# A change to a kernel

A Trainium2 kernel in Tile. Each change is traced through the code before it is run; then its result is given, and at the end why.

## The inputs

From the reference program:

~~~python
D_MODEL = 2048
BATCH = 1
SEQ = 256
DEPTH = 2
CHUNK = 64
PE_DIM = 256
EPS = 1e-6
RNN_WIDTH = 2048
RNN_BLOCKS = 16
RNN_BLOCK = 128
CONV_WIDTH = 4
LRU_C = 8.0
ATT_HEADS = 16
HEAD_DIM = 128
KV_HEADS = 4
ATT_WIDTH = 2048
KV_WIDTH = 512
IDX_HEADS = 16
IDX_DIM = 64
TOPK_MAX = 256
Q_BLOCK = 128
N_BUCKETS = 32
MAX_DISTANCE = 128
SG_CHUNK = 128
SG_GROUPS = 16
SG_GROUP = 128
SG_WIDTH = 2048
EVEN_SPLITS = (RNN_WIDTH, RNN_WIDTH, ATT_WIDTH, KV_WIDTH, KV_WIDTH, ATT_WIDTH, IDX_HEADS * IDX_DIM, IDX_DIM, IDX_HEADS)
EVEN_IN = 2 * RNN_WIDTH + 2 * ATT_WIDTH + 2 * KV_WIDTH + IDX_HEADS * IDX_DIM + IDX_DIM + IDX_HEADS
ODD_IN = 3 * SG_WIDTH
N_EVEN = (DEPTH + 1) // 2
N_ODD = DEPTH // 2
kernel_name = 'hybrid_rglru_dsa_sgu_trunk'
_first_inputs = setup_inputs
~~~

The reference program's inputs, by name, type and shape:

~~~text
x: float32 [1, 256, 2048]
p: float32 [2, 1, 256, 256]
norm_gain: float32 [2, 2048]
rel_bias: float32 [32, 16]
even_w_in: float32 [1, 2048, 10320]
conv_w: float32 [1, 4, 2048]
conv_b: float32 [1, 2048]
lru_w_r: float32 [1, 16, 128, 128]
lru_b_r: float32 [1, 16, 128]
lru_w_i: float32 [1, 16, 128, 128]
lru_b_i: float32 [1, 16, 128]
lru_lambda: float32 [1, 2048]
q_norm: float32 [1, 128]
k_norm: float32 [1, 128]
even_w_out: float32 [1, 4096, 2048]
odd_w_in: float32 [1, 2048, 6144]
sg_ln_g: float32 [1, 2048]
sg_ln_b: float32 [1, 2048]
sg_w_s: float32 [1, 16, 128, 128]
sg_b_s: float32 [1, 16, 128]
odd_w_out: float32 [1, 2048, 2048]
pe_w: float32 [2, 256, 2048]
pe_gate_norm: float32 [2, 2048]
pe_w_gate: float32 [2, 2048, 2048]
~~~

## The kernel

This version passes the check below. Parts that the changes do not touch are left out, as marked.

~~~python
from collections import deque
from contextlib import ExitStack
import concourse.bass as bass
import concourse.tile as tile
from concourse import mybir
from concourse._compat import with_exitstack
import concourse._compat as _compat
def _quiet(msg, *args, **kwargs):
    pass
_compat.warn_once_per_call_stack = _quiet
_compat.log.warn_once_per_call_stack = _quiet
bass.log.warn_once_per_call_stack = _quiet
F32 = mybir.dt.float32
F32R = mybir.dt.float32r
AF = mybir.ActivationFunctionType
OP = mybir.AluOpType
AX = mybir.AxisListType
PSUM = bass.MemoryType.PSUM
DRAM = bass.MemoryType.DRAM
T = 256
D = 2048
KT = 16
PAIRS = 8
H = 16
KV = 4
IH = 16
EPS = 1e-6
IDX_SCALE = (64 ** -0.5) * (16 ** -0.5)
NEG = -1e30
OUT_OF_RANGE = -3.0e38
TAKEN = -3.4e38
TAKEN_ABOVE = -3.39e38
GELU_C = 0.7978845608028654
GELU_A = 0.044715
C_NG = 0
C_PG = 32
C_CW = 64
C_CB = 128
C_BR = 144
C_BI = 160
C_LAM = 176
C_QN = 192
C_KN = 193
C_ALL = 194
N_BUCKET_COLS = 384
PAIRED = ('o',)
HALVES = ('g0', 'y', 'g1')
O_PAIRS = 2
LOADS_AHEAD = 5
AHEAD = 3
class Kept(list):
    pass
class Chunk:
    def __init__(self, ap, cols, mm, half=False):
        self.ap, self.cols, self.mm, self.half = ap, cols, mm, half
        self.prev = self.next = self.raw = self.hl = None
        self.spawn = []
    def follows(self, prev):
        self.prev = prev
        if prev is not None:
            prev.next = self
class Trunk:
    def __init__(self, ctx, tc, a):
        self.tc, self.nc, self.a = tc, tc.nc, a
        pool = lambda name, bufs, **k: ctx.enter_context(tc.tile_pool(name=name, bufs=bufs, **k))
        self.const = pool("const", 1)
        self.small = pool("small", 4)
        self.wraw = pool("wraw", 14)
        self.whl = pool("whl", 5)
        self.buf = pool("buf", 52)
        self.ps = pool("ps", 8, space=PSUM)
        self.dram = pool("dram", 1, space=DRAM)
        self.chunks = []
        self.bg = []
        self.n = 0
        self.done = set()
    def name(self, s):
        self.n += 1
        return f"{s}{self.n}"
    def t(self, shape=(128, 512), dt=F32, name="t"):
        return self.buf.tile(list(shape), dt, tag="b", name=self.name(name))
    def sm(self, shape, name="s"):
        return self.small.tile(shape, F32, tag="s" + "x".join(map(str, shape)), name=self.name(name))
    def kept(self, shape, name="c"):
        return self.const.tile(list(shape), F32, name=self.name(name))
    def pa(self, name="pa"):
        return self.ps.tile([128, 512], F32, tag="a", name=self.name(name))
    def pg(self, name="pg"):
        return self.ps.tile([128, 512], F32, tag="a", name=self.name(name))
    def spawn(self, gen, delay=0):
        self.bg.append([delay, gen])
    def advance(self):
        for e in list(self.bg):
            if e[0] > 0:
                e[0] -= 1
                continue
            try:
                step = next(e[1])
                e[0] = (step or 1) - 1
            except StopIteration:
                self.bg.remove(e)
    def until(self, *keys):
        while not all(k in self.done for k in keys):
            yield
    def wl(self):
        i = self.wnext
        self.wnext += 1
        return [self.a["w"][i, :, o:o + 1024] for o in (0, 1024)]
    def issue_load(self, j):
        c = self.chunks[j]
        if c.prev is None:
            c.raw = self.wraw.tile([128, 1024], F32, tag="raw", name=self.name("raw"))
            self.nc.sync.dma_start(c.raw[:, :c.cols], c.ap)
    def issue_split(self, j):
        nc = self.nc
        c = self.chunks[j]
        raw = c.raw[:, :c.cols]
        hi = self.whl.tile([128, 1024], F32R, tag="hi", name=self.name("hi"))
        lo = self.whl.tile([128, 1024], F32R, tag="lo", name=self.name("lo"))
        nc.scalar.activation(hi[:, :c.cols], raw, AF.Copy)
        self.last_lo = nc.vector.tensor_tensor(lo[:, :c.cols], raw, hi[:, :c.cols].bitcast(F32), op=OP.subtract)
        c.hl = (hi, lo)
        if c.next is not None:
            c.next.raw = c.raw
            nc.gpsimd.dma_start(c.raw, c.next.ap, accum_op=OP.add)
    def feed(self, j, ahead=AHEAD):
        while self.next_split < len(self.chunks) and self.next_split <= j + ahead:
            while self.next_load < len(self.chunks) and self.next_load <= self.next_split + LOADS_AHEAD:
                self.issue_load(self.next_load)
                self.next_load += 1
            self.issue_split(self.next_split)
            self.next_split += 1
    def unit(self, aps, acts, post, n=512, nk=KT, bank=None, order=None):
        st = {}
        bank = bank or self.pg
        order = order or list(range(nk // 2))
        def mm(c):
            def f(hi, lo):
                if c == order[0]:
                    st["ps"] = [bank(), bank()]
                xs = acts()
                for t in range(2):
                    ts = slice(t * 128, (t + 1) * 128)
                    ps = st["ps"][t][:, :n]
                    for k in range(2):
                        kt = c * 2 + k
                        xh, xl = xs[kt // 2]
                        wh, wl = hi[:, k * n:(k + 1) * n], lo[:, k * n:(k + 1) * n]
                        xh, xl = xh[:, kt % 2, ts], xl[:, kt % 2, ts]
                        self.nc.tensor.matmul(ps, xh, wh, start=(c == order[0] and k == 0), stop=False)
                        self.nc.tensor.matmul(ps, xh, wl, start=False, stop=False)
                        self.last_mm = self.nc.tensor.matmul(ps, xl, wh, start=False, stop=(c == order[-1] and k == 1))
                if c == order[-1]:
                    post(st["ps"])
            return f
        return [Chunk(aps[c], 2 * n, mm(c)) for c in order]
    def wunit(self, acts, post, order=None):
        return self.unit(sum((self.wl() for _ in range(4)), []), acts, post, order=order)
    def put(self, *lists):
        for x in lists:
            self.chunks += x
    def spair(self, p, acts, sums, post, order=(0, 1, 2, 3)):
        nc = self.nc
        blk = lambda b, c: self.a["w7"][p, b, c]
        st = {}
        x = lambda par, t: lambda j, i: acts()[j][i][:, par, t * 128:(t + 1) * 128]
        z = lambda n: lambda j, i: sums()[j][i][:, n]
        def first(b):
            if st.get(b) is None:
                st[b] = self.pg(b)
                return True
            return False
        def mm(b, a, c):
            def f(hi, lo):
                new = first(b)
                for k in range(2):
                    j = 2 * c + k
                    wh, wl = hi[:, k * 512:(k + 1) * 512], lo[:, k * 512:(k + 1) * 512]
                    ah, al = a(j, 0), a(j, 1)
                    nc.tensor.matmul(st[b], ah, wh, start=new and k == 0, stop=False, skip_group_check=True)
                    nc.tensor.matmul(st[b], al, wh, start=False, stop=False, skip_group_check=True)
                    self.last_mm = nc.tensor.matmul(st[b], ah, wl, start=False, stop=(c == order[3] and k == 1),
                                                    skip_group_check=True)
                if c == order[3]:
                    after[b].pop(0)()
            return f
        def z_p1():
            st["p1"] = self.t(name="p1")
            nc.scalar.activation(st["p1"], st["Z"], AF.Copy)
        def z_p2():
            st["c11"] = self.t(name="c11")
            nc.scalar.activation(st["c11"], st["Z"], AF.Copy)
        def v_p5():
            st["c22"] = self.t(name="c22")
            nc.vector.tensor_tensor(st["c22"], st["V"], st["p1"], op=OP.add)
        def u_p6():
            st["c12"] = self.t(name="c12")
            nc.vector.tensor_tensor(st["c12"], st["U"], st["p1"], op=OP.add)
        def v_p3():
            nc.vector.scalar_tensor_tensor(st["c12"], st["V"], -1.0, st["c12"], op0=OP.mult, op1=OP.subtract)
        def u_p7():
            nc.vector.scalar_tensor_tensor(st["c22"], st["U"], -1.0, st["c22"], op0=OP.mult, op1=OP.subtract)
            post[1](Kept([st["c12"], st["c22"]]))
        def u_p4():
            nc.vector.tensor_tensor(st["p1"], st["U"], st["p1"], op=OP.add)
            post[0](Kept([st["c11"], st["p1"]]))
        after = {"Z": [z_p1, z_p2], "V": [v_p5, v_p3], "U": [u_p6, u_p7, u_p4]}
        out, chains = [], {}
        for b, w, chain, a in (("Z", 0, 0, x(0, 0)), ("V", 1, 0, z(1)), ("Z", 2, 1, x(1, 0)), ("U", 3, 0, z(2)),
                               ("V", 3, 2, z(3)), ("U", 1, 2, z(0)), ("U", 2, 0, x(1, 1))):
            for i, c in enumerate(order):
                q = Chunk(blk(w, c), 1024, mm(b, a, c), half=i % 2 == 0)
                q.follows(chains.get((chain, c)))
                chains[chain, c] = q
                out.append(q)
        return out
    def half_pair(self, p, acts, sums, st, post):
        nc = self.nc
        x = lambda par, t: lambda j, i: acts()[j][i][:, par, t * 128:(t + 1) * 128]
        z = lambda n: lambda j, i: sums()[j][i][:, n]
        def mm(b, a, c, new, then):
            def f(hi, lo):
                if new and c == 0:
                    st[b] = self.pg(b)
                for k in range(2):
                    wh, wl = hi[:, k * 512:(k + 1) * 512], lo[:, k * 512:(k + 1) * 512]
                    ah, al = a(2 * c + k, 0), a(2 * c + k, 1)
                    nc.tensor.matmul(st[b], ah, wh, start=new and c == 0 and k == 0, stop=False, skip_group_check=True)
                    nc.tensor.matmul(st[b], al, wh, start=False, stop=False, skip_group_check=True)
                    self.last_mm = nc.tensor.matmul(st[b], ah, wl, start=False, stop=(c == 1 and k == 1),
                                                    skip_group_check=True)
                if c == 1:
                    then()
            return f
        def copy(o, b):
            def f():
                st[o] = self.t(name=o)
                nc.scalar.activation(st[o], st[b], AF.Copy)
            return f
        def add(o, b, q):
            def f():
                st[o] = self.t(name=o)
                nc.vector.tensor_tensor(st[o], st[b], st[q], op=OP.add)
            return f
        def neg(o, b):
            nc.vector.scalar_tensor_tensor(st[o], st[b], -1.0, st[o], op0=OP.mult, op1=OP.subtract)
        def p6():
            add("c12", "U", "c22")()
            neg("c12", "p3")
        def done(i, o0, o1):
            hs = st["h%d" % i]
            for h, o in zip(hs, (o0, o1)):
                nc.vector.tensor_tensor(h, h, st[o], op=OP.add)
            post[i](Kept(hs))
        def p7():
            neg("c22", "U")
            done(1, "c12", "c22")
        def p4():
            add("c21", "U", "p1")()
            done(0, "c11", "c21")
        out, chains = [], {}
        for b, w, chain, a, new, then in (
                ("Z", 0, 0, x(0, 0), True, copy("p1", "Z")), ("W", 3, 2, z(3), True, copy("p3", "W")),
                ("V", 1, 0, z(1), True, add("c22", "V", "p1")), ("Z", 2, 1, x(1, 0), False, copy("c11", "Z")),
                ("U", 3, 0, z(2), True, p6), ("U", 1, 2, z(0), False, p7), ("U", 2, 0, x(1, 1), False, p4)):
            for c in range(2):
                q = Chunk(self.a["w7h"][p, w, c], 1024, mm(b, a, c, new, then), half=c == 0)
                q.follows(chains.get((chain, c)))
                chains[chain, c] = q
                out.append(q)
        return out
    def half_stage(self, key, prev, acts, task, *args, before=None, lead=4, tail=3):
        pre = (lambda c: before(c)) if before else (lambda c: [])
        st = {}
        def rest(i):
            def f(ps):
                st["h%d" % i] = []
                for t in range(2):
                    h = self.t(name="h")
                    self.nc.scalar.activation(h, ps[t], AF.Copy)
                    st["h%d" % i].append(h)
            aps = [None] * 4 + self.wl() + self.wl()
            return self.unit(aps, acts, f, order=[4, 5, 6, 7])
        full = lambda c: pre(c) + self.wunit(acts, self.post(task, c, *args))
        cs = full(2) + rest(1) + rest(0) + full(3)
        ss = self.half_pair(HALVES.index(key), acts, lambda: self.ssum[key], st,
                            [self.post(task, c, *args) for c in (0, 1)])
        ss = ss[:10] + pre(1) + [None, None] + ss[10:12] + pre(0) + [None, None] + ss[12:]
        self.put(cs[:lead])
        cs = cs[lead:]
        n = len(ss) - ss.count(None)
        free = len(cs) - tail - ss.count(None)
        due = 0
        for q in ss:
            if q is None:
                self.chunks.append(cs.pop(0))
                continue
            self.chunks.append(q)
            due += free
            while due >= n:
                due -= n
                self.chunks.append(cs.pop(0))
        self.chunks += cs
    def zip(self, cs, pairs, tail=0, extra=((), ())):
        cs, ss = list(cs), []
        for i, p in enumerate(pairs):
            last = i + 1 == len(pairs)
            ss += p[0 if i == 0 else 4:20]
            ss += [None, *extra[0], *p[20:24], *extra[1]] if last and extra[0] else p[20:24]
            ss += ([None] * (2 if extra[1] else 3) if last else pairs[i + 1][:4]) + p[24:]
        n = len(ss) - ss.count(None)
        free = len(cs) - tail - ss.count(None)
        out, due = [], 0
        for q in ss:
            if q is None:
                out.append(cs.pop(0))
                continue
            out.append(q)
            due += free
            if due >= n:
                due -= n
                out.append(cs.pop(0))
        self.chunks += out + cs
    def sums(self, src, g):
        nc = self.nc
        xe = self.t([128, T], name="xe")
        nc.scalar.activation(xe, src[:, 0], AF.Copy, scale=g[0])
        a11, a21 = xe[:, 0:128], xe[:, 128:256]
        a12, a22 = src[:, 1, 0:128], src[:, 1, 128:256]
        s = self.t([128, 4, 128], name="s")
        nc.vector.scalar_tensor_tensor(s[:, 1], a22, g[1], a21, op0=OP.mult, op1=OP.subtract)
        nc.vector.tensor_tensor(s[:, 0], a11, a21, op=OP.subtract)
        nc.vector.scalar_tensor_tensor(s[:, 3], a12, g[1], a11, op0=OP.mult, op1=OP.subtract)
        nc.vector.scalar_tensor_tensor(s[:, 2], s[:, 1], -1.0, a11, op0=OP.mult, op1=OP.subtract)
        nc.vector.tensor_tensor(s[:, 3], s[:, 1], s[:, 3], op=OP.subtract)
        return s
    def split(self, src, gain=None, scale=None):
        nc = self.nc
        hi = self.t(src.shape, F32R, "xh")
        lo = self.t(src.shape, F32R, "xl")
        if gain is not None:
            for s in range(2):
                g = gain[:, s:s + 1]
                nc.scalar.activation(hi[:, s], src[:, s], AF.Copy, scale=g)
                nc.vector.scalar_tensor_tensor(lo[:, s], src[:, s], g, hi[:, s].bitcast(F32),
                                               op0=OP.mult, op1=OP.subtract)
        elif scale is not None:
            nc.scalar.activation(hi, src, AF.Copy, scale=scale)
            nc.vector.scalar_tensor_tensor(lo, src, scale, hi.bitcast(F32), op0=OP.mult, op1=OP.subtract)
        else:
            nc.scalar.activation(hi, src, AF.Copy)
            nc.vector.tensor_tensor(lo, src, hi.bitcast(F32), op=OP.subtract)
        return hi, lo
    def fm(self, a0, a1, name="fm"):
        pt = self.pa(name)
        with self.tc.issue_after(self.last_mm.ins):
            for k in range(2):
                for t, x in ((0, a0), (1, a1)):
                    self.nc.tensor.transpose(pt[:, k * T + t * 128:k * T + (t + 1) * 128],
                                             x[:, k * 128:(k + 1) * 128], self.ident)
        return pt.rearrange("p (a b) -> p a b", a=2)
    def rms(self, ss, key):
        nc = self.nc
        m = self.sm([128, 2])
        nc.vector.tensor_reduce(m, ss, axis=AX.X, op=OP.add)
        nc.vector.tensor_scalar(m, m, 1.0 / D, EPS, op0=OP.mult, op1=OP.add)
        r = self.kept([128, 4], "r" + key)
        nc.gpsimd.tensor_tensor(r[:, 0:2], m, self.mhalf[:, 0:2], op=OP.pow)
        nc.gpsimd.tensor_scalar(r[:, 2:4], r[:, 0:2], 0.5, None, op0=OP.mult)
        self.r[key] = r
        self.done.add("r" + key)
    def rt(self, key, t):
        return self.r[key][:, t:t + 1]
    def rth(self, key, t):
        return self.r[key][:, 2 + t:3 + t]
    def consts(self):
        nc, a = self.nc, self.a
        self.cols = self.kept([128, C_ALL], "cols")
        nc.sync.dma_start(self.cols, a["cols"])
        self.ident = self.kept([128, 128], "ident")
        nc.gpsimd.dma_start(self.ident, a["ident"])
        self.mhalf = self.kept([128, 8], "mhalf")
        nc.gpsimd.memset(self.mhalf, -0.5)
        warm = self.kept([128, 8], "warm")
        nc.scalar.activation(warm, self.mhalf, AF.Tanh)
        self.r = {}
    def bias_table(self):
        nc, a = self.nc, self.a
        rel = self.kept([32, H], "rel")
        nc.gpsimd.dma_start(rel, a["rel_bias"])
        oh = self.kept([32, N_BUCKET_COLS], "oh")
        nc.gpsimd.dma_start(oh, a["onehot"])
        yield 4
        ps = self.pa("bt")
        with self.tc.issue_after(self.last_mm.ins):
            nc.tensor.matmul(ps[:H, :N_BUCKET_COLS], rel, oh, start=True, stop=True)
        sb = self.kept([H, N_BUCKET_COLS], "bt")
        nc.scalar.activation(sb, ps[:H, :N_BUCKET_COLS], AF.Copy)
        bd = self.bias_d = self.dram.tile([H, 128, 512], F32, name="bias_d")
        yield
        nc.scalar.dma_start(bass.AP(tensor=bd.tensor, offset=bd.offset, ap=[[128 * 512, H], [513, 128], [1, 383]]),
                            sb[:, None, :383].to_broadcast([H, 128, 383]))
        self.done.add("bias")
    def lru_params(self):
        nc = self.nc
        lam = self.cols[:, C_LAM:C_LAM + 16]
        sm = lambda: self.kept([128, 16], "lp")
        ab, e, w, w2, acc, den = sm(), sm(), sm(), sm(), sm(), sm()
        self.sp2, self.spm4 = sm(), sm()
        self.hbr, self.hbi = sm(), sm()
        nc.vector.scalar_tensor_tensor(ab, lam, -1.0, lam, op0=OP.mult, op1=OP.max)
        nc.vector.tensor_scalar(self.hbr, self.cols[:, C_BR:C_BR + 16], 0.5, None, op0=OP.mult)
        nc.vector.tensor_scalar(self.hbi, self.cols[:, C_BI:C_BI + 16], 0.5, None, op0=OP.mult)
        nc.scalar.activation(e, ab, AF.Exp, scale=-1.0)
# ... lines 415 to 515 left out
    def evac(self, ps, key, name):
        out = []
        for t in range(2):
            x = ps[t] if isinstance(ps, Kept) else self.t(name=name)
            self.nc.scalar.activation(x, ps[t], AF.Copy, scale=self.rt(key, t))
            out.append(x)
        return out
    def head_sums(self, xs, ss):
        sq = self.t([128, 128], name="sq")
        for t in range(2):
            for h in range(4):
                x = xs[t][:, h * 128:(h + 1) * 128]
                self.nc.vector.scalar_tensor_tensor(sq, x, 1.0, x, op0=OP.mult, op1=OP.mult, accum_out=ss[:, t, h:h + 1])
    def flat(self, x):
        return x.rearrange("p a b -> p (a b)")
# ... lines 531 to 556 left out
    def v_task(self, ps):
        self.v = self.evac(ps, "x", "v")
        self.done.add("v")
        yield
    def q_task(self, g, ps):
        nc = self.nc
        qs = self.evac(ps, "x", "q")
# ... lines 564 to 578 left out
        for p in range(2):
            self.spawn(self.head_pair(g, p, qT[p]), 0)
            yield 5
    def head_pair(self, g, p, qT):
# ... lines 583 to 600 left out
        yield
        parts = ((0, 256, 1), (256, 384, 0))
        mx = self.sm([128, 4])
        sm = self.sm([128, 4])
        for h in range(2):
            l = self.t([128, 384], name="L")
            for i, (c0, c1, t) in enumerate(parts):
                x = 2 * i + h
                nc.vector.scalar_tensor_tensor(l[:, c0:c1], lg[h][:, c0:c1], self.rq[g][:, t, 2 * p + h:2 * p + h + 1],
                                               bm[h][:, c0:c1], op0=OP.mult, op1=OP.add)
                nc.vector.tensor_reduce(mx[:, x:x + 1], l[:, c0:c1], axis=AX.X, op=OP.max, negate=True)
            L.append(l)
            yield
        for h in range(2):
            for i, (c0, c1, t) in enumerate(parts):
                x = 2 * i + h
                nc.scalar.activation(L[h][:, c0:c1], L[h][:, c0:c1], AF.Exp, bias=mx[:, x:x + 1],
# ... lines 618 to 633 left out
        for h in range(2):
# ... lines 635 to 637 left out
            nc.tensor.matmul(po[:, o1:o1 + 128], PT[h][:, 256:384], self.v[1][:, kv], start=False, stop=True)
        yield from self.until(f"gb{g}")
        y = self.t(name="yb")
        for h in range(2):
# ... lines 642 to 647 left out
        yield
        self.yb[2 * g + p] = self.split(self.fm(y[:, 0:T], y[:, T:2 * T], "ybt"))
        yield
    def gb_task(self, g, ps):
        nc = self.nc
        out = []
        for t in range(2):
            th = self.t(name="gb")
            nc.scalar.activation(th, ps[t], AF.Tanh, scale=self.rth("x", t))
            nc.vector.scalar_tensor_tensor(th, th, 1.0, ps[t], op0=OP.add, op1=OP.mult)
            out.append(th)
        self.sgb[g] = out
        self.done.add(f"gb{g}")
        yield
    def ga_task(self, c, ps):
        nc = self.nc
        xs = self.evac(ps, "x", "ga")
        out = []
        for t in range(2):
            th = self.t(name="th")
            nc.scalar.activation(th, ps[t], AF.Tanh, scale=self.rth("x", t))
            nc.vector.scalar_tensor_tensor(th, th, 1.0, xs[t], op0=OP.add, op1=OP.mult)
            out.append(th)
        yield
# ... lines 672 to 676 left out
    def xa_task(self, c, ps):
        nc = self.nc
        xs = self.evac(ps, "x", "xa")
        yield 2
        st = [None, None]
        for p in range(2):
            o = p * T
            xa = self.fm(xs[0][:, o:o + T], xs[1][:, o:o + T], "xat")
            yield from self.lru_gates(2 * c + p, xa, st, p)
        yield
        for a0, d, ti in st:
            nc.scalar.activation(d, d, AF.Sqrt)
        for a0, d, ti in st:
            nc.gpsimd.tensor_tensor(d, d, ti, op=OP.mult)
        yield 2
        for p, (a0, d, ti) in enumerate(st):
            j = 2 * c + p
            h = self.t([128, 2, T], name="hs")
            for s in range(2):
                nc.vector.tensor_tensor_scan(h[:, s], a0[:, s], d[:, s], 0.0, op0=OP.mult, op1=OP.add)
            yield from self.until(f"ga{j}")
            nc.vector.scalar_tensor_tensor(h, h, 0.5, self.sga.pop(j), op0=OP.mult, op1=OP.mult)
            yield
            self.ya[j] = self.split(h)
    def lru_gates(self, j, xa, st, p):
        nc = self.nc
        col = lambda c: self.cols[:, c:c + 1]
        w = self.t([128, 4, 128], name="lw")
        nc.gpsimd.dma_start(w, self.a["lru_w"][j])
        xc = self.t([128, 2, T], name="xc")
        for s in range(2):
            f = 2 * j + s
            nc.scalar.activation(xc[:, s], xa[:, s], AF.Identity, bias=col(C_CB + f), scale=col(C_CW + 48 + f))
        for s in range(2):
            f = 2 * j + s
            for k in (1, 2, 3):
                nc.vector.scalar_tensor_tensor(xc[:, s, k:], xa[:, s, :T - k], col(C_CW + (3 - k) * 16 + f),
                                               xc[:, s, k:], op0=OP.mult, op1=OP.add)
        wh, wl = self.split(w)
        yield
        xh, xl = self.split(xc)
        yield 2
        th = []
        for gate, b in ((0, self.hbr), (1, self.hbi)):
            pg = self.pa("gate")
            x = self.t([128, 2, T], name="tg")
            for s in range(2):
                g, o = gate * 2 + s, pg[:, s * T:(s + 1) * T]
                nc.tensor.matmul(o, wh[:, g], xh[:, s], start=True, stop=False)
                nc.tensor.matmul(o, wh[:, g], xl[:, s], start=False, stop=False)
                nc.tensor.matmul(o, wl[:, g], xh[:, s], start=False, stop=True)
            for s in range(2):
                f = 2 * j + s
                nc.scalar.activation(x[:, s], pg[:, s * T:(s + 1) * T], AF.Tanh, bias=b[:, f:f + 1], scale=0.5)
            th.append(x)
        yield
        tr, ti = th
        d = self.t([128, 2, T], name="tt")
        a0 = self.t([128, 2, T], name="a0")
        for s in range(2):
            f = 2 * j + s
            nc.scalar.activation(d[:, s], tr[:, s], AF.Tanh, bias=self.sp2[:, f:f + 1], scale=self.sp2[:, f:f + 1])
            nc.scalar.activation(a0[:, s], tr[:, s], AF.Exp, bias=self.spm4[:, f:f + 1], scale=self.spm4[:, f:f + 1])
        nc.vector.scalar_tensor_tensor(ti, ti, 1.0, xc, op0=OP.add, op1=OP.mult)
        yield
        nc.vector.scalar_tensor_tensor(d, a0, 1.0, d, op0=OP.add, op1=OP.mult)
        nc.vector.tensor_scalar(a0, d, -1.0, 1.0, op0=OP.mult, op1=OP.add)
        nc.vector.scalar_tensor_tensor(d, d, 2.0, d, op0=OP.subtract, op1=OP.mult)
        nc.vector.tensor_scalar(d, d, 0.0, -0.25, op0=OP.min, op1=OP.mult)
        st[p] = (a0, d, ti)
    def squares(self, h, key, c, t):
        if key not in self.ss:
            self.ss[key] = self.kept([128, 2, 4], "ss")
            self.nss[key] = 0
        j = self.t(name="junk")
        self.nc.scalar.activation(j, h, AF.Square, accum_out=self.ss[key][:, t, c:c + 1])
    def to_acts(self, hs, c, key, gain_col):
        for p in range(2):
            j = 2 * c + p
            o = p * T
            g = self.cols[:, gain_col + 2 * j:gain_col + 2 * j + 2]
            pt = self.fm(hs[0][:, o:o + T], hs[1][:, o:o + T], "ht")
            self.hs.setdefault(key, {})[j] = self.split(pt, g)
            if key in PAIRED or key in HALVES and j < 4:
                self.spawn(self.sums_task(key, j, self.sums(pt, (g[:, 0:1], g[:, 1:2]))))
        for t in range(2):
            self.squares(hs[t], key, c, t)
        self.nss[key] += 1
        if self.nss[key] == 4:
            self.rms(self.ss[key], key)
    def sums_task(self, key, j, s):
        self.ssum.setdefault(key, {})[j] = self.split(s)
        yield
    def load_x(self, c, name="xr"):
        xs = []
        for t in range(2):
            x = self.t(name=name)
            self.nc.sync.dma_start(x, self.a["x"][t * 128:(t + 1) * 128, c * 512:(c + 1) * 512])
            xs.append(x)
        return xs
    def add_x_task(self, c, ps):
        xs = self.load_x(c)
        yield
        for t in range(2):
            self.nc.vector.tensor_tensor(xs[t], ps[t], xs[t], op=OP.add)
        self.h[c] = xs
    def park(self, c):
        hs = self.h.pop(c)
        for t in range(2):
            self.hd[c, t] = self.dram.tile([128, 512], F32, name=self.name("hd"))
            self.nc.sync.dma_start(self.hd[c, t], hs[t])
    def fetch(self, c):
        self.h[c] = []
        for t in range(2):
            h = self.t(name="hr")
            self.nc.sync.dma_start(h, self.hd[c, t])
            self.h[c].append(h)
    def add_h_task(self, c, layer, ps):
        if layer == 1:
            self.fetch(c)
            yield
        hs = self.h[c]
        for t in range(2):
            self.nc.vector.tensor_tensor(hs[t], ps[t], hs[t], op=OP.add)
        yield
        if layer == 1 and "g1" in PAIRED:
            self.park(c)
        self.to_acts(hs, c, f"g{layer}", C_PG + 16 * layer)
        yield
    def gate_task(self, c, layer, ps):
        nc = self.nc
        yield from self.until(f"rg{layer}")
        key = f"g{layer}"
        e = self.e.pop((layer, c))
        if layer == 1 and "g1" in PAIRED:
            self.fetch(c)
            yield
        hs = self.h[c]
        last = layer == 1 and c == 3
        step = 256 if last else 512
        for t in range(2):
            z = self.t(name="z")
# ... lines 819 to 830 left out
    def load_p(self, layer):
        p = self.t([128, 2, T], name="p")
        self.nc.gpsimd.dma_start(p, self.a["pT"][layer])
        yield 2
        self.pT[layer] = {0: self.split(p)}
    def gelu2(self, xs):
        nc = self.nc
        ys = []
# ... lines 839 to 848 left out
    def ov_task(self, c, ps):
# ... lines 850 to 855 left out
        for t in range(2):
            nc.vector.bn_stats(self.st[t][:, c], vs[t])
            self.ov[c, t] = vs[t]
        yield
        if len(self.ov) == 8:
            yield from self.ln()
    def load_ln(self, c):
        self.lnp[c] = []
        for src in ("ln_g", "ln_b"):
            x = self.t(name=src)
            ap = self.a[src]
            self.nc.gpsimd.dma_start(x, bass.AP(tensor=ap.tensor, offset=ap.offset + c * 512, ap=[[0, 128], [1, 512]]))
            self.lnp[c].append(x)
    def ln(self):
# ... lines 870 to 881 left out
        for i, c in enumerate((2, 3, 0, 1)):
# ... lines 883 to 886 left out
            for t in range(2):
                v = self.ov[c, t]
                nc.vector.scalar_tensor_tensor(v, v, mv[t][:, 0:1], g, op0=OP.subtract, op1=OP.mult)
                nc.vector.scalar_tensor_tensor(v, v, sc[t][:, 1:2], b, op0=OP.mult, op1=OP.add)
# ... lines 891 to 906 left out
    def ou_task(self, c, ps):
        us = self.evac(ps, "o", "u")
        yield from self.gelu2(us)
        self.u[c] = us
        self.done.add(f"u{c}")
    def mix_task(self, c):
# ... lines 913 to 915 left out
        for t in range(2):
            pm = self.pa("mix")
            for i in range(4):
                s = slice(i * 128, (i + 1) * 128)
                nc.tensor.matmul(pm[:, s], self.ws[c][:, i], self.ov[c, t][:, s], start=True, stop=True)
            u = self.u[c][t]
            for i in range(4):
# ... lines 923 to 927 left out
    def og_task(self, c, ps):
# ... lines 929 to 931 left out
        for t in range(2):
            y = self.t(name="og")
            nc.scalar.activation(y, ps[t], AF.Tanh, scale=self.rth("o", t))
            nc.vector.scalar_tensor_tensor(y, y, 1.0, ps[t], op0=OP.add, op1=OP.mult)
# ... lines 936 to 938 left out
        for p in range(2):
            o = p * T
            yt = self.fm(ys[0][:, o:o + T], ys[1][:, o:o + T], "yt")
            self.y[2 * c + p] = self.split(yt, scale=0.25)
            if "y" in PAIRED or "y" in HALVES and 2 * c + p < 4:
                self.spawn(self.sums_task("y", 2 * c + p, self.sums(yt, (0.25, 0.25))))
        yield
    def post(self, task, *args, delay=0):
        return lambda ps: self.spawn(task(*args, ps), delay)
    def come(self, key):
        return ([4, 5, 6, 7, 2, 3, 0, 1], (2, 3, 1, 0)) if key in PAIRED else (list(range(8)), (0, 1, 2, 3))
    def stage(self, key, prev, p, acts, task, *args, before=None, lead=5, tail=0):
        if key in HALVES:
            return self.half_stage(key, prev, acts, task, *args, before=before)
        pre = (lambda c: before(c)) if before else (lambda c: [])
        order, by4 = self.come(prev)
        if key not in PAIRED:
            for c in range(4):
                self.put(pre(c), self.wunit(acts, self.post(task, c, *args), order=order))
            return
        plain = sum((pre(c) + self.wunit(acts, self.post(task, c, *args), order=order) for c in (2, 3)), [])
        pair = self.spair(p, acts, lambda: self.ssum[key], [self.post(task, c, *args) for c in (0, 1)], order=by4)
        self.put(plain[:lead])
        self.zip(plain[lead:], [pair], tail, (pre(1), pre(0)))
    def gate_layer(self, layer, p, **kw):
        e = lambda c: self.unit([self.a["pe_w"][layer, c]], lambda: self.pT[layer],
                                lambda ps: self.e.__setitem__((layer, c), ps), nk=2, bank=self.pa)
        self.stage(f"g{layer}", "y" if layer else "", p, lambda: self.hs[f"g{layer}"], self.gate_task, layer, before=e, **kw)
    def program(self):
        nc, a = self.nc, self.a
        self.wnext = 0
        self.next_load = self.next_split = 0
        self.rq, self.sgb, self.yb, self.sga, self.ya, self.ss = {}, {}, {}, {}, {}, {}
        self.h, self.hs, self.pT, self.e, self.ov, self.u, self.y = {}, {}, {}, {}, {}, {}, {}
        self.nss = {}
        self.st, self.lnp = None, {}
        self.xs, self.ssum, self.hd = {}, {}, {}
        xs = lambda: self.xs
        for i in range(3):
            self.put(self.unit([a["idx_w"][i, :, o * 736:(o + 1) * 736] for o in range(8)], xs,
                               self.post(self.idx_task, i), n=368))
        wu = lambda acts, task, *args, **kw: self.put(self.wunit(acts, self.post(task, *args), **kw))
        wu(xs, self.k_task)
        wu(xs, self.v_task)
        for g in range(4):
            wu(xs, self.q_task, g)
            wu(xs, self.gb_task, g)
        for c in range(4):
            wu(xs, self.xa_task, c)
            wu(xs, self.ga_task, c)
        for c in range(4):
            wu(lambda: self.yb, self.add_x_task, c)
        for c in range(4):
            wu(lambda: self.ya, self.add_h_task, c, 0)
        self.chunks[-8].spawn.append(lambda: self.load_p(0))
        index = {k: i for i, k in enumerate(PAIRED)}
        mark = len(self.chunks)
        self.gate_layer(0, index.get("g0"))
        by2, by4 = self.come("g0")
        self.chunks[mark + 18].spawn.append(self.odd_params)
        hs, so = lambda: self.hs["o"], lambda: self.ssum["o"]
        tasks = (self.ov_task, self.ou_task, self.og_task)
        plain = [self.wunit(hs, self.post(task, c), order=by2)
                 for i, task in enumerate(tasks) for c in range(2 if i < O_PAIRS else 0, 4)]
        pairs = [self.spair(len(PAIRED) + i - 1 if i else index["o"], hs, so, [self.post(task, 0), self.post(task, 1)],
                            order=by4) for i, task in enumerate(tasks[:O_PAIRS])]
        for c in range(4):
            plain[2][0].spawn.append(lambda c=c: self.mix_task(c))
        plain = sum(plain, [])
        self.put(plain[:4])
        self.zip(plain[4:], pairs, tail=3 if O_PAIRS == 3 else 10)
        n = len(self.chunks)
        self.stage("y", "o" if O_PAIRS == 3 else "", index.get("y"), lambda: self.y, self.add_h_task, 1)
        self.chunks[n + 8].spawn.append(lambda: self.load_p(1))
        self.gate_layer(1, index.get("g1"), tail=3)
        x = []
        def load_xt(j):
            t = self.t([128, 2, T], name="x")
            nc.sync.dma_start(t, a["xT"][:, 2 * j:2 * j + 2])
            x.append(t)
        with self.tc.manual_schedule():
# ... lines 1020 to 1022 left out
            self.issue_load(1)
            load_xt(1)
            self.issue_load(2)
            for j in range(2, PAIRS):
                load_xt(j)
            self.next_load = 3
            for j in range(PAIRS):
                g = self.cols[:, C_NG + 2 * j:C_NG + 2 * j + 2]
                if j in (0, 1, 3):
                    self.feed(-1, {0: 1, 1: 2, 3: 3}[j])
                self.xs[j] = self.split(x[j], g)
        def x_norm():
            for c in range(4):
                for t, v in enumerate(self.load_x(c, "xn")):
                    if t == 0:
                        self.squares(v, "x", c, t)
                    else:
                        nc.vector.scalar_tensor_tensor(v, v, 1.0, v, op0=OP.mult, op1=OP.mult,
                                                       accum_out=self.ss["x"][:, t, c:c + 1])
                yield
            self.rms(self.ss["x"], "x")
        self.spawn(x_norm(), 8)
        self.spawn(self.bias_table(), 8)
        for j in range(len(self.chunks)):
            if j == 96:
                with self.tc.issue_after(self.last_lo.ins):
                    self.lru_params()
            c = self.chunks[j]
            for mk in c.spawn:
                self.spawn(mk())
            self.feed(j)
            c.mm(*c.hl)
            if not c.half:
                self.advance()
        while self.bg:
            self.advance()
@with_exitstack
def trunk(ctx, tc, a):
    Trunk(ctx, tc, a).program()
def _buckets():
    import numpy as np
    large = ((8, 8), (12, 9), (16, 10), (23, 11), (32, 12), (46, 13), (64, 14), (91, 15))
    oh = np.zeros((32, N_BUCKET_COLS), np.float32)
    for m in range(N_BUCKET_COLS):
        rel = m - 255
        n = abs(rel)
        b = n if n < 8 else [v for lo, v in large if n >= lo][-1]
        oh[b + (16 if rel > 0 else 0), m] = 1.0
    return oh
def _layout(i):
    import numpy as np
    c = lambda v: np.ascontiguousarray(np.asarray(v))
    def tm(w):
        n = w.shape[1] // 512
        return w.reshape(4, 4, 128, n, 512).transpose(3, 0, 2, 1, 4).reshape(n * 4, 128, 2048)
    colsf = lambda v: np.asarray(v).reshape(-1, 128).T
    we = np.asarray(i["even_w_in"])[0]
    wo = np.asarray(i["even_w_out"])[0]
    od = np.asarray(i["odd_w_in"])[0]
    oo = np.asarray(i["odd_w_out"])[0]
    wg = np.asarray(i["pe_w_gate"])
    o = np.cumsum([0, 2048, 2048, 2048, 512, 512, 2048, 1024, 64, 16])
    xa, ga, q, k, v, gb, iq, ik, iw = (we[:, o[n]:o[n + 1]] for n in range(9))
    parts = [tm(k), tm(v)]
    for b in range(4):
        s = slice(512 * b, 512 * (b + 1))
        parts += [tm(q[:, s]), tm(gb[:, s])]
    for b in range(4):
        s = slice(512 * b, 512 * (b + 1))
        parts += [tm(xa[:, s]), tm(ga[:, s])]
    ov, ou, og = od[:, 2048:4096], od[:, :2048], od[:, 4096:]
    seven = lambda w: w[:, :1024].reshape(4, 2, 2, 128, 2, 512).transpose(2, 4, 0, 3, 1, 5).reshape(4, 4, 128, 1024)
    tm2 = lambda w: w.reshape(2, 4, 128, 512).transpose(0, 2, 1, 3).reshape(2, 128, 2048)
    def plain(key, w):
        if key in HALVES:
            return np.concatenate([tm(w[:, 1024:1536]), tm2(w[1024:, 512:1024]), tm2(w[1024:, :512]), tm(w[:, 1536:])])
        return tm(w[:, 1024:] if key in PAIRED else w)
    parts += [tm(wo[2048:]), tm(wo[:2048]), plain("g0", wg[0]), plain("o", ov), plain("o", ou), tm(og[:, 1024:] if O_PAIRS == 3 else og),
              plain("y", oo), plain("g1", wg[1])]
    whole = {"g0": wg[0], "o": ov, "y": oo, "g1": wg[1]}
    half = lambda w: w[:1024, :1024].reshape(2, 2, 2, 128, 2, 512).transpose(2, 4, 0, 3, 1, 5).reshape(4, 2, 128, 1024)
    w7h = np.stack([half(whole[k]) for k in HALVES])
    w7 = np.stack([seven(whole[k]) for k in PAIRED] + [seven(w) for w in (ou, og)[:O_PAIRS - 1]])
    idx = np.concatenate([ik, iw, iq], axis=1).reshape(KT, 128, 3, 368).transpose(2, 1, 0, 3).reshape(3, 128, KT * 368)
    pe = np.asarray(i["pe_w"]).reshape(2, 2, 128, 4, 512).transpose(0, 3, 2, 1, 4).reshape(2, 4, 128, 1024)
    cols = np.concatenate([colsf(i["norm_gain"]), colsf(i["pe_gate_norm"]), colsf(np.asarray(i["conv_w"])[0]),
                           colsf(i["conv_b"]), colsf(i["lru_b_r"]), colsf(i["lru_b_i"]), colsf(i["lru_lambda"]),
                           colsf(i["q_norm"]), colsf(i["k_norm"])], axis=1)
    lw = np.stack([np.asarray(i["lru_w_r"])[0], np.asarray(i["lru_w_i"])[0]]).reshape(2, PAIRS, 2, 128, 128)
    lw = lw.transpose(1, 3, 0, 2, 4).reshape(PAIRS, 128, 4, 128)
    wsT = np.asarray(i["sg_w_s"])[0].reshape(4, 4, 128, 128).transpose(0, 3, 1, 2)
    return {
        "w": np.concatenate(parts, axis=0),
        "w7": c(w7),
        "w7h": c(w7h),
        "idx_w": c(idx),
        "pe_w": c(pe),
        "cols": c(cols),
        "lru_w": c(lw),
        "wsT": c(wsT),
        "b_s": c(np.asarray(i["sg_b_s"])[0].T),
        "ln_g": c(np.asarray(i["sg_ln_g"])[0]),
        "ln_b": c(np.asarray(i["sg_ln_b"])[0]),
        "rel_bias": c(i["rel_bias"]),
        "x": c(np.asarray(i["x"])[0]),
        "xT": c(np.asarray(i["x"])[0].reshape(T, KT, 128).transpose(2, 1, 0)),
        "pT": c(np.asarray(i["p"])[:, 0].reshape(2, T, 2, 128).transpose(0, 3, 2, 1)),
        "ident": np.eye(128, dtype=np.float32),
        "onehot": _buckets(),
    }
def kernel(**inputs):
    import numpy as np
    import concourse.bacc as bacc
    from concourse.bass_utils import run_bass_kernel_spmd
    nc = bacc.Bacc("TRN2", target_bir_lowering=False, num_devices=1)
    arrays = _layout(inputs)
    a = {k: nc.dram_tensor("in_" + k, list(v.shape), F32, kind="ExternalInput").ap() for k, v in arrays.items()}
    a["out"] = nc.dram_tensor("out", [T, D], F32, kind="ExternalOutput").ap()
    with tile.TileContext(nc) as tc:
        trunk(tc, a)
    r = run_bass_kernel_spmd(nc, [{"in_" + k: v for k, v in arrays.items()}], core_ids=[0])
    return np.asarray(r.results[0]["out"]).reshape(1, T, D)
~~~

## The check

Each version is built for the chip and then run in the instruction-level simulator with its race detector on. The run must end, and the outputs must be finite and agree with the reference within bounds. A version can fail by a data race, a semaphore race, a deadlock, NaN or inf, wrong values, a read of memory that it has not written, or a refusal by the build. The simulator fills memory that was never written with NaN and refuses most reads of bytes that still belong to an earlier tile. Tile gives a tile its slot at its first write; tiles of one tag take their slots in the order in which the code first writes them, while other ready work may be reordered; a deadlock over slots is found when the kernel is built.

## Change 1, to the kernel above

~~~diff
--- before.py
+++ after.py
@@ -43,8 +43,8 @@
 C_KN = 193
 C_ALL = 194
 N_BUCKET_COLS = 384
-PAIRED = ('o',)
-HALVES = ('g0', 'y', 'g1')
+PAIRED = ('x', 'o')
+HALVES = ('g0', 'y', 'g1', 'ya')
 O_PAIRS = 2
 LOADS_AHEAD = 5
 AHEAD = 3
@@ -65,9 +65,9 @@
         pool = lambda name, bufs, **k: ctx.enter_context(tc.tile_pool(name=name, bufs=bufs, **k))
         self.const = pool("const", 1)
         self.small = pool("small", 4)
-        self.wraw = pool("wraw", 14)
+        self.wraw = pool("wraw", 13)
         self.whl = pool("whl", 5)
-        self.buf = pool("buf", 52)
+        self.buf = pool("buf", 54)
         self.ps = pool("ps", 8, space=PSUM)
         self.dram = pool("dram", 1, space=DRAM)
         self.chunks = []
@@ -214,7 +214,7 @@
                 chains[chain, c] = q
                 out.append(q)
         return out
-    def half_pair(self, p, acts, sums, st, post):
+    def half_pair(self, p, acts, sums, st, post, first=0):
         nc = self.nc
         x = lambda par, t: lambda j, i: acts()[j][i][:, par, t * 128:(t + 1) * 128]
         z = lambda n: lambda j, i: sums()[j][i][:, n]
@@ -224,7 +224,7 @@
                     st[b] = self.pg(b)
                 for k in range(2):
                     wh, wl = hi[:, k * 512:(k + 1) * 512], lo[:, k * 512:(k + 1) * 512]
-                    ah, al = a(2 * c + k, 0), a(2 * c + k, 1)
+                    ah, al = a(first + 2 * c + k, 0), a(first + 2 * c + k, 1)
                     nc.tensor.matmul(st[b], ah, wh, start=new and c == 0 and k == 0, stop=False, skip_group_check=True)
                     nc.tensor.matmul(st[b], al, wh, start=False, stop=False, skip_group_check=True)
                     self.last_mm = nc.tensor.matmul(st[b], ah, wl, start=False, stop=(c == 1 and k == 1),
@@ -272,6 +272,7 @@
     def half_stage(self, key, prev, acts, task, *args, before=None, lead=4, tail=3):
         pre = (lambda c: before(c)) if before else (lambda c: [])
         st = {}
+        first = 4 if key == "ya" else 0
         def rest(i):
             def f(ps):
                 st["h%d" % i] = []
@@ -279,12 +280,13 @@
                     h = self.t(name="h")
                     self.nc.scalar.activation(h, ps[t], AF.Copy)
                     st["h%d" % i].append(h)
-            aps = [None] * 4 + self.wl() + self.wl()
-            return self.unit(aps, acts, f, order=[4, 5, 6, 7])
+            aps = self.wl() + self.wl()
+            aps = aps + [None] * 4 if first else [None] * 4 + aps
+            return self.unit(aps, acts, f, order=list(range(4 - first, 8 - first)))
         full = lambda c: pre(c) + self.wunit(acts, self.post(task, c, *args))
         cs = full(2) + rest(1) + rest(0) + full(3)
         ss = self.half_pair(HALVES.index(key), acts, lambda: self.ssum[key], st,
-                            [self.post(task, c, *args) for c in (0, 1)])
+                            [self.post(task, c, *args) for c in (0, 1)], first)
         ss = ss[:10] + pre(1) + [None, None] + ss[10:12] + pre(0) + [None, None] + ss[12:]
         self.put(cs[:lead])
         cs = cs[lead:]
@@ -698,6 +700,8 @@
             nc.vector.scalar_tensor_tensor(h, h, 0.5, self.sga.pop(j), op0=OP.mult, op1=OP.mult)
             yield
             self.ya[j] = self.split(h)
+            if j >= 4:
+                self.spawn(self.sums_task("ya", j, self.sums(h, (1.0, 1.0))))
     def lru_gates(self, j, xa, st, p):
         nc = self.nc
         col = lambda c: self.cols[:, c:c + 1]
@@ -980,16 +984,18 @@
         wu = lambda acts, task, *args, **kw: self.put(self.wunit(acts, self.post(task, *args), **kw))
         wu(xs, self.k_task)
         wu(xs, self.v_task)
-        for g in range(4):
-            wu(xs, self.q_task, g)
-            wu(xs, self.gb_task, g)
+        rest = []
+        for g in range(1, 4):
+            rest.append(self.wunit(xs, self.post(self.q_task, g)))
+            rest.append(self.wunit(xs, self.post(self.gb_task, g)))
+        self.zip(sum(rest, []), [self.spair(PAIRED.index("x"), xs, lambda: self.ssum["x"],
+                                            [self.post(self.gb_task, 0), self.post(self.q_task, 0)])], tail=20)
         for c in range(4):
             wu(xs, self.xa_task, c)
             wu(xs, self.ga_task, c)
         for c in range(4):
             wu(lambda: self.yb, self.add_x_task, c)
-        for c in range(4):
-            wu(lambda: self.ya, self.add_h_task, c, 0)
+        self.stage("ya", "", None, lambda: self.ya, self.add_h_task, 0)
         self.chunks[-8].spawn.append(lambda: self.load_p(0))
         index = {k: i for i, k in enumerate(PAIRED)}
         mark = len(self.chunks)
@@ -1041,7 +1047,15 @@
                                                        accum_out=self.ss["x"][:, t, c:c + 1])
                 yield
             self.rms(self.ss["x"], "x")
+        def x_sums():
+            for j in range(PAIRS):
+                o = C_NG + 2 * j
+                s = self.sums(x[j], (self.cols[:, o:o + 1], self.cols[:, o + 1:o + 2]))
+                yield
+                self.ssum.setdefault("x", {})[j] = self.split(s)
+                yield
         self.spawn(x_norm(), 8)
+        self.spawn(x_sums(), 16)
         self.spawn(self.bias_table(), 8)
         for j in range(len(self.chunks)):
             if j == 96:
@@ -1084,7 +1098,7 @@
     o = np.cumsum([0, 2048, 2048, 2048, 512, 512, 2048, 1024, 64, 16])
     xa, ga, q, k, v, gb, iq, ik, iw = (we[:, o[n]:o[n + 1]] for n in range(9))
     parts = [tm(k), tm(v)]
-    for b in range(4):
+    for b in range(1, 4):
         s = slice(512 * b, 512 * (b + 1))
         parts += [tm(q[:, s]), tm(gb[:, s])]
     for b in range(4):
@@ -1095,13 +1109,14 @@
     tm2 = lambda w: w.reshape(2, 4, 128, 512).transpose(0, 2, 1, 3).reshape(2, 128, 2048)
     def plain(key, w):
         if key in HALVES:
-            return np.concatenate([tm(w[:, 1024:1536]), tm2(w[1024:, 512:1024]), tm2(w[1024:, :512]), tm(w[:, 1536:])])
+            r = w[:1024] if key == "ya" else w[1024:]
+            return np.concatenate([tm(w[:, 1024:1536]), tm2(r[:, 512:1024]), tm2(r[:, :512]), tm(w[:, 1536:])])
         return tm(w[:, 1024:] if key in PAIRED else w)
-    parts += [tm(wo[2048:]), tm(wo[:2048]), plain("g0", wg[0]), plain("o", ov), plain("o", ou), tm(og[:, 1024:] if O_PAIRS == 3 else og),
+    parts += [tm(wo[2048:]), plain("ya", wo[:2048]), plain("g0", wg[0]), plain("o", ov), plain("o", ou), tm(og[:, 1024:] if O_PAIRS == 3 else og),
               plain("y", oo), plain("g1", wg[1])]
-    whole = {"g0": wg[0], "o": ov, "y": oo, "g1": wg[1]}
-    half = lambda w: w[:1024, :1024].reshape(2, 2, 2, 128, 2, 512).transpose(2, 4, 0, 3, 1, 5).reshape(4, 2, 128, 1024)
-    w7h = np.stack([half(whole[k]) for k in HALVES])
+    whole = {"ya": wo[:2048], "x": np.concatenate([gb[:, :512], q[:, :512]], axis=1), "g0": wg[0], "o": ov, "y": oo, "g1": wg[1]}
+    half = lambda w: w[:, :1024].reshape(2, 2, 2, 128, 2, 512).transpose(2, 4, 0, 3, 1, 5).reshape(4, 2, 128, 1024)
+    w7h = np.stack([half(whole[k][1024:] if k == "ya" else whole[k][:1024]) for k in HALVES])
     w7 = np.stack([seven(whole[k]) for k in PAIRED] + [seven(w) for w in (ou, og)[:O_PAIRS - 1]])
     idx = np.concatenate([ik, iw, iq], axis=1).reshape(KT, 128, 3, 368).transpose(2, 1, 0, 3).reshape(3, 128, KT * 368)
     pe = np.asarray(i["pe_w"]).reshape(2, 2, 128, 4, 512).transpose(0, 3, 2, 1, 4).reshape(2, 4, 128, 1024)
~~~

### Trace

1. Hunks in order.
 - `PAIRED` gains 'x' first; `HALVES` gains 'ya' last. These index `w7` and `w7h`.
 - `wraw` goes 14 to 13 and `buf` 52 to 54.
 - `half_pair` takes `first`, an offset on the activation index.
 - `half_stage`: `first = 4` for "ya"; `rest` uses chunks 0..3.
 - `xa_task` spawns sums of `h` for j >= 4.
 - `program`: q and gb of group 0 become an `spair`; the ya projection goes through `stage`.
 - `x_sums` is spawned at delay 16.
 - `_layout` reorders `w`, `w7`, `w7h`.

2. Space. A raw tile is 1024 x 4 = 4 KiB and a buf tile 512 x 4 = 2 KiB. The change is -4 + 4 = 0 KiB per partition, and the `kept` tiles do not grow.

3. Does 'x' at index 0 shift `w7` correctly? The stack is [x, o, ou]. The x pair reads `PAIRED.index("x")` = 0. The o pair reads `index["o"]` = 1, and ou reads `len(PAIRED) + 1 - 1` = 2. These match. `come` is called with "g0" alone, which is not paired.

4. Do the rows of `w` stay in step with `wnext`? k and v take 4 + 4. Then `rest` calls `wunit` for q1, gb1, q2, gb2, q3, gb3 when the lists are built, and `range(1, 4)` in `_layout` stacks exactly that order. xa/ga follow, then wo[2048:]. For ya, `full(2)+rest(1)+rest(0)+full(3)` draws 4 + 2 + 2 + 4 rows. `plain("ya", ...)` gives `tm(w[:, 1024:1536])` 4, `tm2(r[:, 512:1024])` 2, `tm2(r[:, :512])` 2, and the last `tm` 4. In step.

5. Does the ya half use the right rows? `rest` has `aps = wl + wl + [None] * 4` and order 0..3, so kt runs 0..7, rows 0..1023, and `r = w[:1024]` agrees. Start falls at c = 0, stop at c = 3, k = 1. The half pair reads j = 4 + 2c + k: 4, 5 at c = 0 and 6, 7 at c = 1, which is rows 1024..2047. `half(whole[k][1024:])` reshapes 1024 rows to (c, k, par, 128), then to block par*2+col. The other keys pass `[:1024]`, as the old `half` sliced. The index is 3 in both places.

6. Is the x pair's output assigned properly? `whole["x"]` is [gb0 | q0], 1024 columns wide. `post[0]` gets c11 and the p1 tile (left column block, gb) and `post[1]` gets c12, c22 (q). The posts are listed as gb, q. `evac` on a `Kept` scales in place; `gb_task` reads `ps[t]` as an SBUF operand, legal for ScalarE and VectorE, and both inputs start at partition 0, so no quadrant differs.

7. Is `ssum["x"]` written before the first read? `x_sums` begins at the 17th advance and each j takes two: sums at 17, split at 18; j = 3 at 23 and 24; j = 7 at 31 and 32. idx, k and v are 24 + 8 + 8 = 40 chunks, each with an advance, before the first pair chunk; the V block, first to read sums, is later still. Names match: key "x", indices 0..7. `x[j]` is a Python list filled before the loop, and its tile lives until that emitted read. The gain columns start at `C_NG + 2j`, the ones `split` uses for `xs`.

8. Are the new operands legal? `self.sums(h, (1.0, 1.0))` passes immediates, which activation scale and the VectorE scalar accept; the Trainium skill's ScalarE page allows scale as an immediate or a per-partition pointer. `h` is `[128, 2, T]` and is not overwritten after its split, so sums and split read the same values.

9. Is `ssum["ya"]` in time? xa3 is followed by 8 ga3 chunks and 32 add_x chunks, with an advance on each. The second half of xa_task waits for ga6 and ga7, then needs a few advances plus one for `sums_task`. ya itself is needed at the start of `full(2)`, before the W block needs its sums. Parts of ga_task are not printed, but the window is the former one.

10. Can 13 raw slots block? A chain holds its raw tile between splits. In the x pair chain 0 holds 4, and chain 2 holds up to 4 in blocks 5 and 6. Loads run `next_split..next_split+5`, six chunks, about half of them plain since `free` = 48 - 20 - 3 = 25 against n = 28. That is 4 + 4 + 3 = 11. At the three forced `None` chunks chain 2 is nearly finished, so about 4 + 1 + 4. In the o/ou junction the next pair's Z heads replace chain 2: 4 + 4 + 3, or 4 + 2 + 5 around it. Half stages hold only 2 per chain. These fit 13.

11. PSUM. Z lives over blocks 1-3, V over 2-5, U over 4-7, so two pair banks at once, plus two for the open plain unit: four of eight. Attention gets four in that stretch, where it formerly had six. The `lg` allocation sits in unprinted lines of head_pair, so its peak is not countable here. Each plain unit's post runs at the advance after its closing chunk, since plain chunks have `half` False, so those banks drop at once.

12. SBUF buf slots. In the pair phase xs hold 16 and ssum["x"] 16, k and v several, and the pair temporaries p1, c11, c22, c12 four. The rest of the 54 serve head pairs and topk, partly unprinted. Sums are last read in block 6, when about 21 plain chunks are out (q1, gb1 and part of q2), so one group's attention overlaps them. This is the tightest place, and the total cannot be formed.

13. buf in the ya stage. Late in add_x: yb 16, ya 16, ssum ya 8, h 8 = 48, leaving 6 for loads and sums temporaries. Once add_x closes, yb's 16 go; then ya 16 + ssum 8 + h 8 + halves 4 + temporaries 6 = 42. Near the end ya 16 + h 8 + g0 activations 12 + g0 sums 8 = 44 plus temporaries. Within 54.

14. `half_stage` ordering: rest(1) and rest(0) are 4 chunks each, so h1 and h0 are written well before p7 and p4 read them through `done`. `add_h_task` reads `self.h[c]`, set by add_x long before, in order 2, 1, 0, 3; `nss` counts to 4 regardless of order, and each c writes its own columns.

15. Shifted indices. xa now starts at chunk 116 rather than 104, and `lru_params` at 96 still precedes its readers. `mark + 18` and `n + 8` are relative. `chunks[-8]` lies in the plain remainder or the last pair chunks; `spawn` is honoured either way.

16. Numerics: the pair uses the same hi/lo products as the o pair, with sums split likewise. The indexer weights stay on the direct path, so selection is not disturbed.

17. Weighing. Layout, indices, names and timing all close. What stays open is slot pressure in buf and PSUM while the x pair runs beside attention, with deadlock as the failure there. The riskiest new access is the V block's read of `ssum["x"]`, closed by `self.ssum.setdefault("x", {})[j] = self.split(s)`, emitted by the 32nd advance. The forecast is a pass, with deadlock as the main alternative.

Verdict before the run: it passes the check (chance of passing: 73 in 100).

### Result

The version passed the check. It also gave the right result on a Trainium2 chip.

## Why change 1 passed

A near version deadlocked:

~~~text
DeadlockException: Deadlock detected!
Tile ga957_4422 (needed by I-4423, InstActivation from kernel.py::520) is waiting for a slot of tag 'b' of pool 'buf' (bufs=56); all of that tag's slots are held by a0942_4350, ga956_4420, tt941_4349, xc948_4385, xh21_117, xh26_129, xh28_135, xh33_147, xh35_153, xh361_1659, xh37_159, xh390_1802, xh39_165, xh41_171, xh462_2122, xh491_2265, xh563_2585, xh592_2728, xh674_3086, xh703_3229, xh795_3685, xh807_3725, xh811_3737, xh821_3779, xh895_4155, xh907_4195, xh911_4207, xh921_4249, xh949_4394, xh954_4416, xl22_118, xl27_130, xl29_136, xl34_148, xl362_1660, xl36_154, xl38_160, xl391_1803, xl40_16 [cut]
[cut]
~~~

From that version to this one (the hunks that bear on the fault; 7 others are left out):

~~~diff
--- before.py
+++ after.py
@@ -225,5 +225,5 @@
                 for k in range(2):
                     wh, wl = hi[:, k * 512:(k + 1) * 512], lo[:, k * 512:(k + 1) * 512]
-                    ah, al = a(2 * c + k, 0), a(2 * c + k, 1)
+                    ah, al = a(first + 2 * c + k, 0), a(first + 2 * c + k, 1)
                     nc.tensor.matmul(st[b], ah, wh, start=new and c == 0 and k == 0, stop=False, skip_group_check=True)
                     nc.tensor.matmul(st[b], al, wh, start=False, stop=False, skip_group_check=True)
@@ -273,4 +273,5 @@
         pre = (lambda c: before(c)) if before else (lambda c: [])
         st = {}
+        first = 4 if key == "ya" else 0
         def rest(i):
             def f(ps):
@@ -280,10 +281,11 @@
                     self.nc.scalar.activation(h, ps[t], AF.Copy)
                     st["h%d" % i].append(h)
-            aps = [None] * 4 + self.wl() + self.wl()
-            return self.unit(aps, acts, f, order=[4, 5, 6, 7])
+            aps = self.wl() + self.wl()
+            aps = aps + [None] * 4 if first else [None] * 4 + aps
+            return self.unit(aps, acts, f, order=list(range(4 - first, 8 - first)))
         full = lambda c: pre(c) + self.wunit(acts, self.post(task, c, *args))
         cs = full(2) + rest(1) + rest(0) + full(3)
         ss = self.half_pair(HALVES.index(key), acts, lambda: self.ssum[key], st,
-                            [self.post(task, c, *args) for c in (0, 1)])
+                            [self.post(task, c, *args) for c in (0, 1)], first)
         ss = ss[:10] + pre(1) + [None, None] + ss[10:12] + pre(0) + [None, None] + ss[12:]
         self.put(cs[:lead])
@@ -699,5 +701,5 @@
             yield
             self.ya[j] = self.split(h)
-            if j < 4:
+            if j >= 4:
                 self.spawn(self.sums_task("ya", j, self.sums(h, (1.0, 1.0))))
     def lru_gates(self, j, xa, st, p):
~~~

The weakest place is the x_a/g_a stretch. The indexer-to-`xa` activations (16 `b` tiles) stay until the last `ga` unit has read them, and 16 `yb` tiles stay until the units that post `add_x_task` have read them. Every `ya[j]` adds two, and each early `ssum["ya"][j]` adds two more.

The near version had `if j < 4`, so four sums were split while all this was live. Its message stops at `ga957`, the second `evac` tile of a `ga_task`, likely c = 2 by the numbering. The visible `xh` holders number 26: eight from `xh21` to `xh41`, eight from `xh361` to `xh703`, eight from `xh795` to `xh921` (likely four `ya` and four sums), and `xh949`, `xh954`. With an `xl` partner each (the list is cut) that is 52; `a0942`, `ga956`, `tt941`, `xc948` make 56, all slots.

Here `if j >= 4`, with `first = 4`, leaves no sums at that point: 56 - 8 = 48, inside 54. At c = 3 `ssum` holds four tiles for j = 4, 5. Those for j = 6, 7 follow `until(f"ga{j}")` on the last `ga` unit, whose `post` comes after the final read of `xs`. The rule, from the message and the code: a slot returns only after its tile's last access, here mostly a read.

The trace in hindsight. Slot pressure was named as the danger, but placed in another stretch than the one where the near version jammed. Step 12's "This is the tightest place" rested on left-out head-pair and topk lines, a guess; the near run jammed at a `ga` evacuation instead. Step 13 counted add_x and the ya stage (48, 42, 44 recount) but never x_a/g_a, and step 9 checked the sums only for being early enough, not for how long they hold slots. The counts of 116 chunks, 25 free, 28 pair chunks and advances 17 to 32 recount. A slip of wording in step 7: the Python list is `x`, and `x[j]` is one of its tiles. The pass settles the doubts of steps 11 and 12 for PSUM and buf beside attention.

To carry over. When a change keeps derived operands for a later stage, count the pool's live tiles at the moment they are made, beside the older operands not yet read for the last time, and not only in the stage that uses them.
